# A change to a kernel

A Trainium2 kernel in raw Bass. Each change is traced through the code before it is run; then its result is given, and at the end why.

## The inputs

From the reference program:

~~~python
D_MODEL = 1024
BATCH = 1
SEQ = 512
DEPTH = 2
DEC_BATCH = 8
DEC_SEQ = 4
PAST_LEN = 4096
PAGE_SIZE = 128
CHUNK = 128
A_HEADS = 4
D_A = D_MODEL // 2
A_HEAD_DIM = D_A // A_HEADS
POOL_WINDOWS = (2, 4, 8, 16)
B_GROUPS = len(POOL_WINDOWS)
D_B = D_MODEL // 2
B_GROUP_DIM = D_B // B_GROUPS
POOL_HIST = max(POOL_WINDOWS) - 1
D_C = D_MODEL // 2
CONV_C = 31
D_D = D_MODEL // 2
CONV_D = 3
N_MEM = 256
MEM_HEADS = 4
MEM_HEAD_DIM = D_MODEL // MEM_HEADS
N_GROUPS = 4
EXPERTS_PER_GROUP = 4
N_EXPERTS = N_GROUPS * EXPERTS_PER_GROUP
TOP_K_INNER = 2
D_EXPERT = 512
DN_ALPHA = (2 * DEPTH) ** 0.25
DN_BETA = (8 * DEPTH) ** -0.25
N_EVEN = (DEPTH + 1) // 2
N_ODD = DEPTH // 2
LN_EPS = 1e-5
kernel_name = 'hybrid_gmlp_pool_conformer_shortconv_hmoe_step'
~~~

The reference program's inputs, by name, type and shape:

~~~text
x_prompt: float32 [1, 512, 1024]
x_sample: float32 [8, 4, 1024]
cache_mem_k: float32 [2, 8, 256, 4, 256]
cache_mem_v: float32 [2, 8, 256, 4, 256]
state_pool: float32 [1, 8, 15, 512]
state_conv_c: float32 [1, 8, 30, 512]
state_conv_d: float32 [1, 8, 2, 512]
mem_prompt: float32 [1, 256, 1024]
w_in_ab: float32 [1, 1024, 1536]
ln_v_g: float32 [1, 512]
ln_v_b: float32 [1, 512]
w_spatial: float32 [1, 4, 128, 128]
b_spatial: float32 [1, 4, 128]
w_pool: float32 [1, 4, 128, 128]
pool_scale: float32 [1, 512]
w_out_ab: float32 [1, 1024, 1024]
w_in_cd: float32 [1, 1024, 2560]
conv_c_w: float32 [1, 31, 512]
conv_c_b: float32 [1, 512]
ln_c_g: float32 [1, 512]
ln_c_b: float32 [1, 512]
conv_d_w: float32 [1, 3, 512]
w_out_cd: float32 [1, 1024, 1024]
w_q: float32 [2, 1024, 1024]
w_k: float32 [2, 1024, 1024]
w_v: float32 [2, 1024, 1024]
w_o: float32 [2, 1024, 1024]
w_group: float32 [2, 1024, 4]
b_group: float32 [2, 4]
w_router: float32 [2, 1024, 16]
b_router: float32 [2, 16]
w_gate: float32 [2, 16, 1024, 512]
w_up: float32 [2, 16, 1024, 512]
w_down: float32 [2, 16, 512, 1024]
ln_g: float32 [2, 3, 1024]
ln_b: float32 [2, 3, 1024]
~~~

## The kernel

This version passes the check below. Parts that the changes do not touch are left out, as marked.

~~~python
from contextlib import ExitStack
import concourse.bass as bass
from concourse import mybir
ALU = mybir.AluOpType
ACT = mybir.ActivationFunctionType
AX = mybir.AxisListType.X
F32 = mybir.dt.float32
F32R = mybir.dt.float32r
BF16 = mybir.dt.bfloat16
U32 = mybir.dt.uint32
I32 = mybir.dt.int32
P = 128
def trunk_kernel(nc, a, outs):
    D = a["x_prompt"].shape[2]
    SEQ = a["x_prompt"].shape[1]
    NB, TS = a["x_sample"].shape[0], a["x_sample"].shape[1]
    DEPTH = a["w_q"].shape[0]
    NMEM = a["mem_prompt"].shape[1]
# ... lines 19 to 26 left out
    KC = D // P
    G4 = HALF // P
    NS = NB * TS
    TOK = SEQ + NS
    TILES = SEQ // P + 1
    LASTT = TILES - 1
    MT = NMEM // P
    MOVE = TOK // 2
    PB = MOVE - NS
# ... lines 36 to 44 left out
    UW = 2048
    ROUTE = GROUPS + EXPERTS
    assert (D, SEQ, NS, NMEM, FF, DEPTH, EXPERTS, HIST) == (1024, 512, 32, 256, 512, 2, 16, 15)
    (y_prompt, y_sample, o_memk, o_memv, o_pool_p, o_cc_p, o_cd_p, o_chunk, o_pool_s, o_cc_s, o_cd_s) = outs
    def rows(t):
# ... lines 50 to 57 stand in the diff
    def quarters_of(name):
        return SHORT_FIRST if name == "wout1" else range(4)
    UNITS, RAW, SPL, PLAIN = [], {}, {}, {}
    MOE_RAW, MOE_SPL = {}, {}
    count = {"raw": 0, "spl": 0, "plain": 0}
# ... lines 63 to 71 left out
    def plan(key, dst_split, src, wait_kv=False, pieces=1):
        RAW[key] = count["raw"]
# ... lines 74 to 76 left out
        (SPL if dst_split else PLAIN)[key] = count[kind]
        count[kind] += 1
        UNITS.append(("unit", key, src, wait_kv))
# ... lines 80 to 94 left out
    EARLY, EARLY_LANDED = {}, {"a": 0, "b": 0}
    def plan_early(key, src_ap, place, at, releases, group):
        EARLY_LANDED[group] += 16
        EARLY[key] = (place, at, group)
        UNITS.append(("early", key, src_ap.rearrange("(m p) n -> p m n", p=P), releases))
# ... lines 100 to 104 left out
    plan_rows("wk0", a["w_k"][0])
    plan_rows("wv0", a["w_v"][0])
    for l in range(DEPTH):
        if l:
            plan_memory(("mem", l), a["mem_prompt"][0])
# ... lines 110 to 136 left out
        for u in range(4):
# ... lines 138 to 141 left out
            plan_early((what, l, b), cache_of(l, what[0], b), "lo", slot, [], "b")
        EARLY_LANDED["first", l] = (EARLY_LANDED["a"], EARLY_LANDED["b"])
# ... lines 144 to 154 left out
        EARLY_LANDED["last", l] = (EARLY_LANDED["a"], EARLY_LANDED["b"])
# ... lines 156 to 162 left out
    for u in UNITS:
        if u[0] == "early":
            continue
        if u[0] == "unit":
            key = u[1]
            ring_release.append([(name, table[key] + 1) for name, table in (("rows_used", ROWS), ("lo_made", SPL), ("plain_used", PLAIN))
                                 if key in table])
# ... lines 170 to 174 left out
    def share(semaphore, stages):
        at = 0
        for name, n in stages:
            SHARED[name] = (semaphore, at)
            at += n
# ... lines 180 to 186 left out
    for name, n in LAYERED.items():
        stem, _, rest = name.partition("_")
        share(name, [(f"{stem}{l}_{rest}" if rest else f"{stem}{l}", n) for l in range(DEPTH)])
    for name, parts in (("routing_mm", ("lg{}_mm", "lg{}_tr", "rank{}_mm")), ("routed", ("member{}", "ranked{}", "slots{}", "listed{}")),
                        ("shifted", ("group{}_shift", "expert{}_shift")), ("exponential", ("group{}_exp", "expert{}_exp")),
                        ("only", ("q{}_only", "prob{}_only"))):
        share(name, [(part.format(l), 1) for l in range(DEPTH) for part in parts])
    for event in ("tr", "hi", "lo"):
        share("columns_" + event, [(f"{stage}_{event}", MT if stage in ("mem", "mem2") else 1 if stage == "xs" else TILES)
                                   for stage in ("mem", "x", "xs", "out0", "o0", "mem2", "moe0", "out1", "o1")
                                   if (stage != "mem2" or event != "lo") and (stage != "xs" or event == "lo")])
    share("kv_mm", [("kv_mm", MT), ("kv2_mm", MT)])
    N_SMALL = {0: 5 + NB, 1: 7}
    share("small_landed", [("small_landed0", 16 * N_SMALL[0]), ("small_landed1", 16 * N_SMALL[1])])
    share("small_tr", [("ws_tr", 1), ("hist_tr", 1)])
    for event in ("mv", "rstd"):
        share("norm_" + event, [(f"{stage}_{event}", TILES) for stage in ("v", "out0", "o0", "moe0", "c", "out1", "o1", "moe1")])
    for event in ("gain", "row"):
        share("norm_" + event, [(f"{stage}_{event}", TILES) for stage in ("v", "out0", "o0", "moe0", "out1", "o1", "moe1")])
    share("history", [(name, 1) for name in ("ws_copied", "hist_copied", "hist_zeroed", "hist1_copied")])
# ... lines 207 to 213 stand in the diff
    share("hist1_tr", [("hist1_tr", 1), ("taps_mm", 1)])
    share("glu_gate", [("glu_gate", 4), ("tap_diag", 12)])
    share("norm_res", [(f"{stage}_res", TILES) for stage in ("out0", "o0", "out1", "o1")])
    with ExitStack() as ctx:
# ... lines 218 to 220 left out
        def sig(name):
            name = SHARED.get(name, (name, 0))[0]
            if name not in SIGS:
                SIGS[name] = ctx.enter_context(nc.semaphore("s_" + name))
            return SIGS[name]
        def past(name):
            return SHARED.get(name, (name, 0))[1]
# ... lines 228 to 243 left out
        before = sb("before", [P, P], BF16)
# ... lines 245 to 254 left out
        b_rows_s = sb("b_rows_s", [NS, G4])
# ... lines 256 to 262 left out
        flat = sb("flat", [P, 2, G4, NS])
# ... lines 264 to 271 left out
        rt = sb("rt", [P, 8, TILES])
# ... lines 273 to 285 left out
        mem_rows = area(0, 2048, "p (m n) -> p m n", m=MT)
# ... lines 287 to 296 left out
        wsS = area(7274, 128, "p (g n) -> p g n", NS, g=G4)
        pool_rows = area(7402, 512, p=NB * HIST)
        z_tail = area(7914, 512, p=HIST)
        z_new = area(8426, 512, p=NS)
# ... lines 301 to 316 left out
        WINDOWS = NS * TAPS_C
# ... lines 318 to 358 left out
        A_, B_, C_, D_ = range(4)
        SCORE_BANK, VALUE_BANK = 0, 1
        IDLE_BANK, HIDDEN_BANK = 3, 6
        MIXED_PAIR = (D_, D_, A_, B_)
        def head_rows(hh):
            return slice(hh * NS, (hh + 1) * NS)
        def by_head(rows_of):
            return rows_of.rearrange("p c (h n) -> p c h n", h=HEADS)
        gated_samples = area(7402, G4 * NS, "p (k n) -> p k n", k=G4)
        x_samples = area(7402 + G4 * NS, KC * NS, "p (k n) -> p k n", k=KC)
        att_samples = area(9472, HD // P * P, "p (c n) -> p c n", c=HD // P)
        LAST_ORDER = (LASTT,) + tuple(range(LASTT))
        choice_diag = area(8448, 2 * LASTT * P, "p (t j n) -> p t j n", t=LASTT, j=2)
        sample_back = area(6400, 2 * D, "p (j n) -> p j n", p=NS, j=2)
# ... lines 373 to 377 left out
        def sample_columns(tag, k):
            if tag == "uv":
                return x_samples[:, k, :]
            if tag == "out0":
                return gated_samples[:, k, :] if k < G4 else pz[:, k - G4, cols(LASTT)]
            if tag == "out1":
# ... lines 384 to 390 left out
        def pair_chunks(i):
            return pair_flat(i).rearrange("p (k n) -> p k n", k=KC)
# ... lines 393 to 397 left out
        def cache_tile(key):
            if key in RAW:
                return raw[RAW[key] % RING][:, :]
            place, at, _ = EARLY[key]
            return {"hi": whi_rows, "lo": wlo_rows}[place][at][:, :] if place != "arena" else area(at, UW)
        def wait_cache(eng, key):
            if key in RAW:
                eng.wait_ge(sig(f"raw_landed{RAW[key] % RING}"), LANDED[RAW[key]])
            else:
                place, at, group = EARLY[key]
                first = key[0] == "ks" or key[2] < 2
                eng.wait_ge(sig("cache_" + group), past("cache_" + group) + EARLY_LANDED["first" if first else "last", key[1]]["ab".index(group)])
# ... lines 410 to 440 left out
        for n_, key_ in enumerate(("lnv", "out0", "o0", "moe0", "out1", "o1", "moe1")):
# ... lines 442 to 454 left out
        TAIL_SOURCES = ((HC, lambda g: gluT[:, g, CW - HC:CW]), (NS, lambda g: flat[:, 0, g, :]),
# ... lines 456 to 459 left out
        def again(l, name):
            return sig(f"again{l}_{name}")
        def again_slot(l, unit):
            if unit < 4:
                return raw[(MOE_RAW[l] + 6 * EXPERTS + unit) % RING][:, :]
            return whi_rows[(MOE_SPL[l] + 6 * EXPERTS + unit - 8) % RING][:, :]
        def again_gathered(l):
# ... lines 467 to 473 stand in the diff
                    _, key, src, wait_kv = u
                    if wait_kv:
                        if key[1]:
                            sp.wait_ge(sig("tails_stored"), 16 * (1 + NB + 2 * MT))
                        else:
                            for par in range(2):
                                sp.wait_ge(sig(f"kv_stored{par}"), 16 * MT)
                    wait_release(sp, i_raw)
# ... lines 482 to 487 stand in the diff
                    continue
                if u[0] == "early":
                    _, key, src, releases = u
                    for name, value in releases:
                        sp.wait_ge(sig(name), past(name) + value)
                    sp.dma_start(cache_tile(key).rearrange("p (m n) -> p m n", m=MT), src).then_inc(sig("cache_" + EARLY[key][2]), 16)
# ... lines 494 to 498 left out
                def expert_load(k, i, w, e):
                    slot = moe_slot(l, k)
                    if k < RING:
                        wait_release(sp, rb + k)
                    elif k == RING:
                        sp.wait_ge(sig(f"o{l}_mm"), past(f"o{l}_mm") + LASTT)
                    elif k == RING + 1:
                        sp.wait_ge(sig("plain_used"), PLAIN[("vs", l, NB - 1)] + 1)
                    else:
                        sp.wait_ge(sig("lo_made"), MOE_SPL[l] + k - MOE_RING + 1 + 12 * i)
# ... lines 509 to 512 left out
                    sp.dma_start(moe_raw[slot].rearrange("p (k n) -> p k n", k=src.shape[1]), src).then_inc(sig(f"raw_landed{slot}"), 16)
# ... lines 514 to 527 left out
                with sp.Fori(0, EXPERTS // 2 - 3) as i:
# ... lines 529 to 533 left out
                n = further_blocks(sp, l)
                def one_block(i):
                    e = sp.value_load(block_expert[0:1, i:i + 1] if isinstance(i, int) else block_expert[0:1, bass.ds(i, 1)], min_val=0, max_val=EXPERTS - 1)
                    for k, w in enumerate((w_gate, w_up, w_down)):
                        for q in range(2):
                            if k == 2:
                                if isinstance(i, int):
                                    sp.wait_ge(sig("split_used"), MOE_SPL[l] + 6 * EXPERTS - 3 + q)
                            elif isinstance(i, int):
                                wait_release(sp, i_raw + 2 * k + q)
                            elif k == q == 0:
                                sp.wait_ge(again(l, "used"), 1 + 6 * i)
                            src = w[q][bass.ds(e, 1)].rearrange("a p k n -> (a p) k n")
                            sp.dma_start(again_slot(l, 2 * k + q).rearrange("p (k n) -> p k n", k=src.shape[1]), src).then_inc(again(l, f"landed{k}"), 16)
                with sp.If(n > 0):
                    one_block(0)
                with sp.If(n > 1):
                    with sp.Fori(1, FURTHER) as i:
                        with sp.If(n > i):
                            one_block(i)
                if l < DEPTH - 1:
                    sp.wait_ge(again(l, "used"), 1 + 6 * n)
                else:
                    sp.wait_ge(sig("rows_ready"), past("rows_ready") + 1)
                    by_row = y_dram.rearrange("(j r) n -> r j n", j=2)
                    for t in LAST_ORDER:
                        if t == LASTT:
                            sp.dma_start(sample_back, by_row[SEQ:TOK]).then_inc(sig("samples_back"), 16)
                        else:
                            sp.dma_start(raw[t][:, :].rearrange("p (j n) -> p j n", j=2), by_row[t * P:(t + 1) * P]).then_inc(sig(f"raw_landed{t}"), 16)
        @block.tensor
        def _(pe):
            def to_columns(tag, t, m, source, ready):
                ready()
                if t >= 2:
                    pe.wait_ge(sig(tag + "_lo"), past(tag + "_lo") + t - 1)
                pair = pair_chunks(C_ + t % 2)
                for k in range(KC):
                    mm = pe.transpose(pair[:, k, 0:m], source[0:m, k * P:(k + 1) * P], ident[0:m, 0:m])
                mm.then_inc(sig(tag + "_tr"), 1)
            def row_product(tag, t, m, lhs_cols, pair, name, first, last, part=None):
                order = quarters_of(name)
                for q in part or order:
                    s = SPL[(name, q)]
                    if first:
                        pe.wait_ge(sig("hi_made"), s + 1)
                        pe.wait_ge(sig("lo_made"), s + 1)
                    for kk in range(2):
                        k = 2 * q + kk
                        for n, (x, w) in enumerate(((xhi, whi), (xlo, whi), (xhi, wlo))):
                            for half in range(2):
                                at = kk * 1024 + 512 * half
                                mm = pe.matmul(ps[0:m, 2 * pair + half, :], x[:, k, lhs_cols], w[s % RING][:, at:at + 512],
                                               start=(q == order[0] and kk == 0 and n == 0), stop=(q == order[-1] and kk == 1 and n == 2))
                    if last:
                        mm.then_inc(sig("split_used"), 1)
                if not last and (part is None or part[-1] == order[-1]):
                    mm.then_inc(sig(tag + "_mm"), 1)
# ... lines 592 to 647 left out
            def keep_clock(bank, n):
                for _ in range(n):
                    pe.matmul(ps[:, bank, 0:P], ident[:, :], ident[:, :], start=True, stop=True)
            def product_then_columns(tag, name, operands_ready, first_half, after_tile=None):
                def turned(n):
                    done = tile_at(tag, n)
                    to_columns(tag, n, rows(done), h[:, done, :], lambda: pe.wait_ge(sig(tag + "_row"), past(tag + "_row") + n + 1))
                for t in range(TILES + 1):
                    tile = tile_at(tag, t) if t < TILES else None
                    if t < TILES and (t or not odd(tag)):
# ... lines 658 to 660 left out
                        part = SHORT_FIRST[2:] if tag == "out1" and t < 2 else None
                        if tag == "out0" and t == 0:
                            row_product(tag, 0, P, cols(0), 0, name, True, False, (0, 1))
# ... lines 664 to 668 left out
                        elif t < LASTT:
                            row_product(tag, t, P, cols(tile), (t + odd(tag)) % 2, name, t == 0, False, part)
                        else:
                            quarters = tuple(quarters_of(name))
                            row_product(tag, t, P, cols(tile), (t + odd(tag)) % 2, name, False, True, quarters[:1])
                            turned(t - 2)
                            row_product(tag, t, P, cols(tile), (t + odd(tag)) % 2, name, False, True, quarters[1:])
                    if after_tile:
                        after_tile(t)
                    if t == TILES:
# ... lines 679 to 682 left out
                        if odd(tag):
                            keep_clock(IDLE_BANK, 11)
                    if t >= 1 and t != LASTT - 1:
                        turned(t - 1)
            def small_operands():
                pe.wait_ge(sig("small_landed0"), past("small_landed0") + 16 * N_SMALL[0])
                for g in range(G4):
                    mm = pe.transpose(ps[:, 4, g * P:(g + 1) * P], ws_rows[:, g, :], ident[:, :])
                mm.then_inc(sig("ws_tr"), 1)
# ... lines 692 to 715 stand in the diff
            for u in range(2):
                for o in range(2):
                    if 2 * u + o >= 2:
                        pe.wait_ge(sig("z_copied"), 2 * u + o - 1)
                    column_product("z", "wz", u, o, o)
            pe.wait_ge(sig("z_copied"), 4)
            def mix(n):
                tile = UV_AT[n]
                m = rows(tile)
# ... lines 725 to 736 left out
            def gated_columns(n):
                m = rows(UV_AT[n])
# ... lines 739 to 754 left out
            def last_rows_of_z():
# ... lines 756 to 759 left out
                for g in range(G4):
                    mm = pe.transpose(ps[0:NS, POOL_BANK + 1, g * P:(g + 1) * P], flat[:, 0, g, :], ident[:, :])
                mm.then_inc(sig("z_back"), 1)
            for t in range(TILES):
                if t >= 2:
                    pe.wait_ge(sig("uv_gelu"), t - 1)
                if t == 0:
                    pe.wait_ge(sig("xs_lo"), past("xs_lo") + 1)
                    sample_product("uv", "wuv", 0)
                else:
                    row_product("uv", t, P, cols(UV_AT[t]), t % 2, "wuv", t == 1, t == LASTT)
                if t == 0:
                    last_rows_of_z()
                else:
                    mix(t - 1)
                    if t == 1:
# ... lines 776 to 809 left out
            def attention(l):
                pe.wait_ge(sig(f"out{l}_hi"), past(f"out{l}_hi") + TILES)
                half_columns(f"q{l}", f"wq{l}", 1, lambda: pe.wait_ge(sig(f"out{l}_lo"), past(f"out{l}_lo") + TILES))
                def key_columns(key, n):
                    wait_cache(pe, key)
                    rows_ = cache_tile(key).rearrange("p (m n) -> p m n", m=MT)
                    for m in range(MT):
                        if n:
                            pe.wait_ge(sig(f"kt{l}_{'ab'[m]}"), past(f"kt{l}_{'ab'[m]}") + n)
                        pair = pair_chunks(C_ + m)
# ... lines 820 to 845 left out
                def prob_columns(t, m):
# ... lines 847 to 849 left out
                    pair = pair_chunks(C_)
# ... lines 851 to 853 left out
                def mixed_values(t):
# ... lines 855 to 859 left out
                    pair = pair_chunks(MIXED_PAIR[t])
# ... lines 861 to 892 left out
                for m in range(MT):
                    mm = pe.transpose(pair_chunks(C_)[:, m, :], prob[:, m * P:(m + 1) * P], ident[:, :])
# ... lines 895 to 909 left out
                row_product(f"o{l}", 0, P, cols(0), B_, f"wo{l}", True, False)
# ... lines 911 to 1083 left out
            def combine_columns(l):
# ... lines 1085 to 1090 left out
                if l == DEPTH - 1:
                    pe.wait_ge(sig(f"scaled{l}"), past(f"scaled{l}") + TILES)
                    halves = [slice(0, 512), slice(512, 1024)]
# ... lines 1094 to 1105 left out
                i = RAW[("mem", l + 1)]
                pe.wait_ge(sig(f"raw_landed{i % RING}"), LANDED[i])
                for m in range(MT):
                    for k in range(KC):
                        at = m * D + k * P
                        mm = pe.transpose(pair_chunks(C_ + m)[:, k, :], raw[i % RING][:, at:at + P], ident[:, :])
# ... lines 1112 to 1131 left out
                for t in range(TILES):
# ... lines 1133 to 1140 left out
                    to_columns(f"moe{l}", t, rows(t), h[:, t, :], lambda: pe.wait_ge(sig(f"moe{l}_row"), past(f"moe{l}_row") + t + 1))
            def conv_layer():
# ... lines 1143 to 1183 left out
                def short_half(t):
                    row_product("out1", t, rows(t), cols(t), t, "wout1", t == 0, False, SHORT_FIRST[:2])
# ... lines 1186 to 1188 left out
                def conv_rows(t):
                    if t >= 3:
                        pe.wait_ge(sig("c_norm"), t - 2)
                    for g in range(G4):
                        mm = pe.transpose(ps[0:rows(t), C_ROWS_BANK[t], g * P:(g + 1) * P], acc[:, g, cols(t)], ident[:, :])
                    mm.then_inc(sig("c_rows"), 1)
                def conv_columns(t):
                    m = rows(t)
# ... lines 1197 to 1231 left out
        def _(act):
            def make_hi(key):
                i, s = RAW[key], SPL[key]
                act.wait_ge(sig(f"raw_landed{i % RING}"), LANDED[i])
                if s >= RING:
                    act.wait_ge(sig("split_used"), s - RING + 1)
                act.activation(whi[s % RING][:, :], raw[i % RING][:, :], ACT.Copy).then_inc(sig("hi_made"), 1)
            def columns_hi(tag, t, m):
# ... lines 1240 to 1248 stand in the diff
            act.dma_start(pool_rows, a["state_pool"][0].rearrange("b i n -> (b i) n")).then_inc(small, 16)
            act.dma_start(wp, a["w_pool"][0].rearrange("g c d -> c g d")).then_inc(small, 16)
            with nc.allow_non_contiguous_dma(reason="a few hundred words, once"):
                act.dma_start(b_rows[:, :], a["b_spatial"][0].rearrange("g t -> t g")).then_inc(small, 16)
# ... lines 1253 to 1255 left out
            names = ("wk0", "wv0")
            n = 0
            for w, name in enumerate(names):
                for m in range(MT):
                    if m == 0:
                        act.wait_ge(sig("kv_mm"), w + 1)
                    else:
                        nxt = [(names[w + 1], q) for q in range(4)] if w < 1 else [("wz", 0), ("wz", 1)]
                        for key in nxt:
                            make_hi(key)
                        act.wait_ge(sig("split_used"), SPL[(name, 3)] + 1)
                    if n >= 2:
# ... lines 1268 to 1275 stand in the diff
            for u in range(2):
                for o in range(2):
                    j = 2 * u + o
                    wait_column(act, "z", "wz", u, o)
# ... lines 1280 to 1283 left out
                make_hi(("wuv", 2 + u))
# ... lines 1285 to 1293 left out
            def gated_hi(t):
                act.wait_ge(sig("a_tr"), t + 1)
                tile = UV_AT[t]
                act.activation(xhi[:, 0:G4, cols(tile)] if tile < LASTT else gated_samples,
                               ps[:, gated_bank(t), :].rearrange("p (g n) -> p g n", g=G4)[:, :, 0:rows(tile)],
                               ACT.Copy).then_inc(sig("a_hi"), 1)
            for t in range(TILES):
                if t == LASTT:
                    for q in range(4):
                        make_hi(("wout0", q))
# ... lines 1304 to 1308 left out
                else:
                    act.wait_ge(sig("ws_copied"), past("ws_copied") + 1)
# ... lines 1311 to 1314 left out
                else:
                    for g in (2, 3, 0, 1):
                        e = act.activation(uv[t % 2][0:NS, 256 * g:256 * g + 256], ps[head_rows(g), 2 * (t % 2), 0:256], ACT.Gelu_apprx_tanh)
                    e.then_inc(sig("uv_gelu"), 1)
                if t == 0:
# ... lines 1320 to 1322 left out
                    act.activation(z_new, ps[0:NS, POOL_BANK + 1, :], ACT.Copy).then_inc(sig("z_back_copied"), 1)
# ... lines 1324 to 1336 left out
            def out_columns(tag, next_units):
                for t in range(TILES):
                    if t == LASTT - 1:
                        for key in next_units[0:3]:
                            make_hi(key)
                    if t == LASTT:
                        make_hi(next_units[3])
                    columns_hi(tag, t, rows(tile_at(tag, t)))
            def key_copy(l, n):
# ... lines 1346 to 1354 left out
                act.activation(dst[:, :, 0:P], pair_chunks(C_), ACT.Copy).then_inc(sig(f"kt{l}_a"), 1)
            def attention(l):
# ... lines 1357 to 1379 left out
                for t in range(LASTT):
# ... lines 1381 to 1383 left out
                    act.activation(probT, pair_chunks(C_), ACT.Copy).then_inc(sig(f"pt{l}_copied"), 1)
# ... lines 1385 to 1390 left out
                    act.activation(xhi[:, :, cols(t)], pair_chunks(MIXED_PAIR[t]), ACT.Copy).then_inc(sig(f"att{l}_hi"), 1)
# ... lines 1392 to 1394 left out
                for q in range(4):
                    act.wait_ge(sig("plain_used"), PLAIN[("vs", l, 2 + q)] + 1)
                    make_hi((f"wo{l}", q))
                act.wait_ge(sig(f"os{l}_tr"), past(f"os{l}_tr") + 1)
                act.activation(att_samples, pair_chunks(C_)[:, 0:HD // P, :], ACT.Copy).then_inc(sig(f"att{l}_hi"), 1)
# ... lines 1400 to 1404 left out
            def router(l):
# ... lines 1406 to 1412 left out
                act.activation(rt[:, 5, :], rt[:, 4, :], ACT.Exp).then_inc(sig(f"expert{l}_exp"), 1)
                act.wait_ge(sig("h_stored"), 16 * TILES * (l + 1))
                act.wait_ge(sig(f"o{l}_tr"), past(f"o{l}_tr") + TILES)
                for t in range(TILES):
                    act.activation(h[0:rows(t), t, :], h[0:rows(t), t, :], ACT.Copy, scale=ALPHA).then_inc(sig(f"scaled{l}"), 1)
            def experts(l):
                def gathered_hi(c, i):
                    n = c + 2 * i
                    act.wait_ge(sig(f"xg{l}_tr"), past(f"xg{l}_tr") + n + 1)
                    act.activation(xgT_hi, pair_chunks(C_), ACT.Copy).then_inc(sig(f"xg{l}_hi"), 1)
# ... lines 1423 to 1488 left out
            def conv_layer():
                for g in range(G4):
# ... lines 1491 to 1496 left out
                    make_hi(("wcx", g))
                for g in range(G4):
# ... lines 1499 to 1504 left out
                    make_hi(("wgb", g) if g < 2 else ("wout1", SHORT_FIRST[g - 2]))
                for q in SHORT_FIRST[2:]:
                    make_hi(("wout1", q))
# ... lines 1508 to 1513 left out
                for n, (m, _) in enumerate(TAIL_SOURCES):
# ... lines 1515 to 1522 left out
                for t in range(TILES):
                    m = rows(t)
# ... lines 1525 to 1533 left out
            for l in range(DEPTH):
# ... lines 1535 to 1538 left out
                for t in range(TILES):
# ... lines 1540 to 1542 left out
                    columns_hi(f"o{l}", t, rows(tile_at(f"o{l}", t)))
# ... lines 1544 to 1553 left out
                for m in range(MT):
                    act.wait_ge(sig("mem2_tr"), past("mem2_tr") + m + 1)
                    act.activation(memT[:, :, m * P:(m + 1) * P], pair_chunks(C_ + m), ACT.Copy).then_inc(sig("mem2_hi"), 1)
# ... lines 1557 to 1572 left out
                for t in range(TILES):
                    if t == 3:
                        memory_rows(1, "wv1", o_memv)
                        for g in range(G4):
                            make_hi(("wglu", g))
# ... lines 1578 to 1580 left out
                    columns_hi(f"moe{l}", t, rows(t))
        @block.vector
        def _(dve):
            link = chained(dve, "dve_chain")
            def make_lo(key):
                i, s = RAW[key], SPL[key]
                dve.wait_ge(sig("hi_made"), s + 1)
                dve.tensor_tensor(wlo[s % RING][:, :], raw[i % RING][:, :], whi[s % RING][:, :].bitcast(F32), ALU.subtract).then_inc(sig("lo_made"), 1)
            def lo_of(out, full, hi):
                return dve.tensor_tensor(out, full, hi.bitcast(F32), ALU.subtract)
            def columns_lo(tag, t, m):
                dve.wait_ge(sig(tag + "_hi"), past(tag + "_hi") + t + 1)
                at = tile_at(tag, t) * P
                lo_of(xlo[:, :, at:at + m], pair_chunks(C_ + t % 2)[:, :, 0:m], xhi[:, :, at:at + m]).then_inc(sig(tag + "_lo"), 1)
# ... lines 1595 to 1602 left out
                dve.wait_ge(sig(tag + "_mv"), past(tag + "_mv") + t + 1)
                dve.scalar_tensor_tensor(out, src, mv[0:m, t, 0:1], gain, ALU.subtract, ALU.mult).then_inc(sig(tag + "_gain"), 1)
            def add_bias(tag, t, m, out, bias):
                dve.wait_ge(sig(tag + "_gain"), past(tag + "_gain") + t + 1)
# ... lines 1607 to 1615 stand in the diff
            dve.wait_ge(sig("ws_tr"), past("ws_tr") + 1)
            dve.tensor_copy(wsT, ps[:, 4, :].rearrange("p (g n) -> p g n", g=G4)).then_inc(sig("ws_copied"), 1)
            dve.wait_ge(sig("hist_tr"), past("hist_tr") + 1)
            for g in range(G4):
                ins = dve.tensor_copy(zT[:, g, ZW:ZL].rearrange("p (b s) -> p b s", b=NB)[:, :, 0:HIST],
# ... lines 1621 to 1631 stand in the diff
                cur = zT[:, g, :]
                for lev in range(g + 1):
                    d, new = 2 ** lev, zsum[lev % 2]
                    first = 2 ** (lev + 1) - 1
# ... lines 1636 to 1647 left out
            def gate(t):
# ... lines 1649 to 1651 left out
                m, bias = rows(UV_AT[t]), b_rows if UV_AT[t] < LASTT else b_rows_s
# ... lines 1653 to 1660 left out
            dve.wait_ge(sig("consts"), 10)
            link(dve.reciprocal(inv_count[:, :], inv_count[:, :]))
            for t in range(TILES):
                m = rows(UV_AT[t])
                v = uv[t % 2][0:m, 512:1024]
                if t == LASTT:
                    make_lo(("wout0", 0))
                    make_lo(("wout0", 1))
                    gate(t - 1)
                    pooled_lo(0)
                    make_lo(("wout0", 2))
# ... lines 1672 to 1681 left out
                else:
                    make_lo(("wout0", 3))
# ... lines 1684 to 1696 left out
            def residual_norm(tag, t, psum_ready):
                tile = tile_at(tag, t)
                m = rows(tile)
# ... lines 1700 to 1713 left out
            def out_norm(tag, name, first_lo, later_lo, last_lo):
                for t in range(TILES):
# ... lines 1716 to 1718 left out
                    if tag == "out0":
                        rest_of_mix(t)
                    if t >= 1:
                        columns_lo(tag, t - 1, rows(tile_at(tag, t - 1)))
                later_lo()
                columns_lo(tag, LASTT, rows(tile_at(tag, LASTT)))
                last_lo()
            def key_copy(l, n):
                key = ("k", l) if n == 0 else ("ks", l, n - 1)
                dst = KT[n % 2]
                dve.wait_ge(sig("plain_used"), PLAIN[key] + 1)
# ... lines 1730 to 1733 left out
                dve.tensor_copy(dst[:, :, P:2 * P], pair_chunks(D_)).then_inc(sig(f"kt{l}_b"), 1)
            def attention(l):
# ... lines 1736 to 1756 left out
                for t in range(LASTT):
# ... lines 1758 to 1762 left out
                    lo_of(xlo[:, :, cols(t)], pair_chunks(MIXED_PAIR[t]), xhi[:, :, cols(t)]).then_inc(sig(f"att{l}_lo"), 1)
# ... lines 1764 to 1777 left out
                columns, only = by_head(pair_chunks(C_)[:, 0:MT, :]), p_only.rearrange("p (h m) b n -> p m h b n", h=HEADS)
# ... lines 1779 to 1791 left out
            def router(l):
# ... lines 1793 to 1827 left out
                dve.tensor_tensor(rt[:, 4, :], rt[:, 3, :], rt[:, 2, :], ALU.subtract).then_inc(sig(f"expert{l}_shift"), 1)
            def weights_and_slots(l):
# ... lines 1830 to 1836 left out
                dve.tensor_tensor(rw[:, :, 1], rt[:, 5, :], rw[:, :, 0], ALU.mult).then_inc(sig(f"slots{l}"), 1)
            def experts(l):
# ... lines 1839 to 1859 left out
                def gathered_lo(c, i):
                    n = c + 2 * i
                    dve.wait_ge(sig(f"xg{l}_hi"), past(f"xg{l}_hi") + n + 1)
                    lo_of(xgT_lo, pair_chunks(C_), xgT_hi).then_inc(sig(f"xg{l}_lo"), 1)
# ... lines 1864 to 1965 left out
            def further_copy(l, i):
                dve.wait_ge(again(l, "tr"), 1 + 2 * i)
                dve.tensor_copy(rowsT, pair_chunks(C_)[:, :, 0:BLK]).then_inc(again(l, "copied"), 1)
# ... lines 1969 to 2033 left out
            def conv_layer():
# ... lines 2035 to 2044 left out
                dve.tensor_copy(rt[:, 7, :], rt[:, 0, :]).then_inc(sig("hist1_copied"), 1)
# ... lines 2046 to 2075 left out
                def to_sequences(dst, width, hist, pair, gate, name):
# ... lines 2077 to 2080 left out
                    dve.tensor_copy(rt[:, 7, :], rt[:, 0, :]).then_inc(sig(name), 1)
# ... lines 2082 to 2165 left out
        def _(pool):
            link = chained(pool, "pool_chain")
            consts = sig("consts")
            link(pool.memset(ident[:, :], 0.0))
            pool.affine_select(out=ident[:, :], in_=ident[:, :], compare_op=ALU.not_equal, fill=1.0, base=0,
                               pattern=[[-1, P]], channel_multiplier=1).then_inc(consts, 1)
            link(pool.memset(before[:, :], 1.0))
            pool.affine_select(out=before[:, :], in_=before[:, :], compare_op=ALU.is_gt, fill=0.0, base=0,
                               pattern=[[1, P]], channel_multiplier=-1).then_inc(consts, 1)
            pool.memset(ones[:, :], 1.0).then_inc(consts, 1)
# ... lines 2176 to 2181 left out
            pool.iota(iota[:, :], pattern=[[1, P + 1]], base=0, channel_multiplier=0, allow_small_or_imprecise_dtypes=True).then_inc(consts, 1)
            link(pool.memset(nobody[:, :], 0.0))
            pool.memset(nobody[0:1, 0:1], float(NOBODY))
            pool.memset(nobody[0:1, 2:3], float(NOBODY)).then_inc(consts, 1)
            for i in range(2):
                pool.iota(tok3[i][:, :, 0], pattern=[[P, TILES]], base=-NOBODY, channel_multiplier=0, allow_small_or_imprecise_dtypes=True)
                pool.iota(tok3[i][:, :, 1], pattern=[[0, TILES]], base=0, channel_multiplier=1, allow_small_or_imprecise_dtypes=True).then_inc(consts, 1)
            pool.iota(inv_count[:, :], pattern=[[1, HIST + 1]], base=1, channel_multiplier=0, allow_small_or_imprecise_dtypes=True).then_inc(consts, 1)
# ... lines 2190 to 2192 left out
            pool.memset(minus_half[:, :], -0.5).then_inc(consts, 1)
            link(pool.memset(valid[:, :], 1.0))
            pool.affine_select(out=valid[:, LASTT:TILES], in_=valid[:, LASTT:TILES], compare_op=ALU.is_ge, fill=0.0, base=NS - 1,
                               pattern=[[0, 1]], channel_multiplier=-1).then_inc(consts, 1)
# ... lines 2197 to 2206 left out
            for out in (o_memk, o_memv):
# ... lines 2208 to 2211 left out
                if n == MT:
                    pool.wait_ge(sig("ws_copied"), past("ws_copied") + 1)
# ... lines 2214 to 2223 left out
            for t in range(TILES):
                reciprocal_deviation("v", t, rows(UV_AT[t]))
                if t == 0:
                    pool.wait_ge(sig("v_row"), past("v_row") + 1)
                    pool.dma_start(o_chunk[0].rearrange("b t n -> (b t) n"), uv[0][0:NS, 512:1024]).then_inc(sig("stored"), 16)
# ... lines 2229 to 2239 left out
            def store_rows(tag, n):
                tile = tile_at(tag, n)
                pool.wait_ge(sig(tag + "_row"), past(tag + "_row") + n + 1)
                pool.dma_start(h_dram[tile * P:tile * P + rows(tile), :], h[0:rows(tile), tile, :]).then_inc(sig("h_stored"), 16)
# ... lines 2244 to 2312 left out
            def combine(l):
# ... lines 2314 to 2317 left out
                if l == DEPTH - 1:
                    pool.wait_ge(sig("marked"), 2 * DEPTH * EXPERTS)
                    pool.tensor_tensor(wait_mark[:, 0:1], minus_half[0:1, :], minus_half[0:1, :], ALU.add).then_inc(sig("rows_ready"), 1)
                    for n in range(TILES + 1):
                        if n < TILES:
                            reciprocal_deviation(tag, n, rows(LAST_ORDER[n]))
                        if n:
# ... lines 2325 to 2327 left out
                            pool.dma_start(out, h[0:rows(t), t, :]).then_inc(sig("stored"), 16)
# ... lines 2329 to 2409 left out
~~~

## The check

Each version is built for the chip and then run in the instruction-level simulator with its race detector on. The run must end, and the outputs must be finite and agree with the reference within bounds. A version can fail by a data race, a semaphore race, a deadlock, NaN or inf, wrong values, a read of memory that it has not written, or a refusal by the build. The simulator fills memory that was never written with NaN and refuses most reads of bytes that still belong to an earlier tile.

## Change 1, to the kernel above

~~~diff
--- before.py
+++ after.py
@@ -50,8 +50,9 @@
         return P if t < LASTT else NS
     TILE_AT = tuple(range(LASTT - 1)) + (LASTT, LASTT - 1)
     UV_AT = (LASTT,) + tuple(range(LASTT))
+    X_AT = tuple(range(MT, TILES)) + tuple(range(MT))
     def tile_at(tag, n):
-        return TILE_AT[n] if tag[:-1] in ("out", "o") else n
+        return TILE_AT[n] if tag[:-1] in ("out", "o") else X_AT[n] if tag == "x" else n
     def cols(t):
         return slice(t * P, t * P + rows(t))
     SHORT_FIRST = (2, 3, 0, 1)
@@ -207,7 +208,6 @@
     share("z_copied", [("z_copied", 4), ("b_copied", G4)])
     share("z_back", [("z_back", 2), ("b_mm", G4)])
     share("early_a", [("mem_landed", 16), ("cache_a", EARLY_LANDED["a"])])
-    share("early_b", [("x_landed", 32), ("cache_b", EARLY_LANDED["b"])])
     share("tails_tr", [("tails_tr", 4), ("rows_summed", LASTT)])
     share("flat_ready", [("flat_ready", 2), ("rows_ready", 1)])
     share("early_b", [("x_landed", 32), ("cache_b", EARLY_LANDED["b"]), ("samples_back", 16)])
@@ -467,7 +467,6 @@
             return xg[0][0:BLK, :]
         @block.sync
         def _(sp):
-            sp.dma_start(mem_rows, a["mem_prompt"][0].rearrange("(m p) n -> p m n", p=P)).then_inc(sig("mem_landed"), 16)
             i_raw = 0
             for u in UNITS:
                 if u[0] == "unit":
@@ -482,6 +481,8 @@
                     for dst, part in src(raw[i_raw % RING][:, :]):
                         sp.dma_start(dst, part).then_inc(sig(f"raw_landed{i_raw % RING}"), 16)
                     i_raw += 1
+                    if key == ("wk0", 0):
+                        sp.dma_start(mem_rows, a["mem_prompt"][0].rearrange("(m p) n -> p m n", p=P)).then_inc(sig("mem_landed"), 16)
                     if key == ("wk0", 3):
                         sp.dma_start(h[:, 0:LASTT, :], a["x_prompt"][0].rearrange("(t p) n -> p t n", p=P)).then_inc(sig("x_landed"), 16)
                         sp.dma_start(h[0:NS, LASTT, :], a["x_sample"].rearrange("b t n -> (b t) n")).then_inc(sig("x_landed"), 16)
@@ -692,24 +693,36 @@
                 for g in range(G4):
                     mm = pe.transpose(ps[:, 5, g * P:g * P + NB * HIST], pool_rows[:, g * P:(g + 1) * P], ident[0:NB * HIST, 0:NB * HIST])
                 mm.then_inc(sig("hist_tr"), 1)
-            pe.wait_ge(sig("consts"), 10)
+            pe.wait_ge(sig("consts"), 1)
+            keep_clock(IDLE_BANK, 10)
             for m in range(MT):
                 to_columns("mem", m, P, mem_rows[:, m, :], lambda: pe.wait_ge(sig("mem_landed"), 16))
-            pe.wait_ge(sig("mem_hi"), past("mem_hi") + MT)
-            pe.wait_ge(sig("mem_lo"), past("mem_lo") + MT)
+            def x_columns(t):
+                tile = tile_at("x", t)
+                to_columns("x", t, rows(tile), h[:, tile, :], lambda: pe.wait_ge(sig("x_landed"), past("x_landed") + 32))
             n = 0
             for name in ("wk0", "wv0"):
                 if name == "wv0":
                     small_operands()
                 for m in range(MT):
+                    if name == "wk0":
+                        pe.wait_ge(sig("mem_hi"), past("mem_hi") + m + 1)
+                        pe.wait_ge(sig("mem_lo"), past("mem_lo") + m + 1)
                     if n >= 2:
                         pe.wait_ge(sig("kv_copied"), n - 1)
-                    row_product("kv", m, P, slice(m * P, m * P + P), n % 2, name, m == 0, m == MT - 1)
+                    last_rows = n == 2 * MT - 1
+                    row_product("kv", m, P, slice(m * P, m * P + P), n % 2, name, m == 0, m == MT - 1, (0, 1) if last_rows else None)
+                    if n == 2 * MT - 2:
+                        pe.wait_ge(sig("ws_copied"), past("ws_copied") + 1)
+                        pe.wait_ge(sig("hist_copied"), past("hist_copied") + 1)
+                        x_columns(0)
+                        x_columns(1)
+                    if last_rows:
+                        x_columns(2)
+                        row_product("kv", m, P, slice(m * P, m * P + P), n % 2, name, False, True, (2, 3))
                     n += 1
-            pe.wait_ge(sig("ws_copied"), past("ws_copied") + 1)
-            pe.wait_ge(sig("hist_copied"), past("hist_copied") + 1)
-            for t in range(TILES):
-                to_columns("x", t, rows(t), h[:, t, :], lambda: pe.wait_ge(sig("x_landed"), 32))
+            x_columns(3)
+            x_columns(4)
             pe.wait_ge(sig("x_hi"), past("x_hi") + TILES)
             pe.wait_ge(sig("x_lo"), past("x_lo") + TILES)
             pe.wait_ge(sig("kv_copied"), 2 * MT)
@@ -1240,9 +1253,10 @@
                 act.wait_ge(sig(tag + "_tr"), past(tag + "_tr") + t + 1)
                 at = tile_at(tag, t) * P
                 act.activation(xhi[:, :, at:at + m], pair_chunks(C_ + t % 2)[:, :, 0:m], ACT.Copy).then_inc(sig(tag + "_hi"), 1)
+            make_hi(("wk0", 0))
             for m in range(MT):
                 columns_hi("mem", m, P)
-            for q in range(4):
+            for q in range(1, 4):
                 make_hi(("wk0", q))
             small = sig("small_landed0")
             act.dma_start(ws_rows, a["w_spatial"][0].rearrange("g t s -> t g s")).then_inc(small, 16)
@@ -1268,8 +1282,11 @@
                         act.wait_ge(sig(f"kv_stored{n % 2}"), 16 * (n // 2))
                     act.activation(kv_rows[n % 2], pair_flat(n % 2), ACT.Copy).then_inc(sig("kv_copied"), 1)
                     n += 1
-            for t in range(TILES):
-                columns_hi("x", t, rows(t))
+                    if n == 2 * MT - 1:
+                        for t in range(3):
+                            columns_hi("x", t, rows(tile_at("x", t)))
+            for t in range(3, TILES):
+                columns_hi("x", t, rows(tile_at("x", t)))
             for u in range(2):
                 make_hi(("wuv", u))
             act.wait_ge(sig("hist_zeroed"), past("hist_zeroed") + 1)
@@ -1607,9 +1624,10 @@
                 dve.wait_ge(sig(tag + "_rstd"), past(tag + "_rstd") + t + 1)
                 row = sig("last_row") if tag == LAST_NORM else sig(tag + "_row")
                 dve.scalar_tensor_tensor(out, out, rstd[0:m, t:t + 1], bias, ALU.mult, ALU.add).then_inc(row, 1)
+            make_lo(("wk0", 0))
             for m in range(MT):
                 columns_lo("mem", m, P)
-            for q in range(4):
+            for q in range(1, 4):
                 make_lo(("wk0", q))
             for q in range(4):
                 make_lo(("wv0", q))
@@ -1621,11 +1639,16 @@
                                       ps[:, 5, g * P:g * P + NB * HIST].rearrange("p (b s) -> p b s", b=NB))
             ins.then_inc(sig("hist_copied"), 1)
             dve.memset(zT[:, :, 0:HIST], 0.0).then_inc(sig("hist_zeroed"), 1)
+            for t in range(3):
+                if tile_at("x", t) == LASTT:
+                    dve.wait_ge(sig("x_hi"), past("x_hi") + t + 1)
+                    dve.tensor_copy(x_samples, pair_chunks(C_ + t % 2)[:, :, 0:NS])
+                columns_lo("x", t, rows(tile_at("x", t)))
             for u in range(2):
                 make_lo(("wz", u))
-            for t in range(TILES):
-                columns_lo("x", t, rows(t))
-            dve.tensor_copy(x_samples, pair_chunks(C_ + LASTT % 2)[:, :, 0:NS]).then_inc(sig("xs_lo"), 1)
+            for t in range(3, TILES):
+                columns_lo("x", t, rows(tile_at("x", t)))
+            dve.tensor_copy(rt[:, 7, :], rt[:, 0, :]).then_inc(sig("xs_lo"), 1)
             for u in range(4):
                 make_lo(("wuv", u))
             def pool_group(g):
~~~

### Trace

1. Hunks in the diff's order.
 - Planning: `X_AT` with MT=2, TILES=5 is (2,3,4,0,1), and `tile_at("x", n)` uses it.
 - The first of two `share("early_b", ...)` lines goes.
 - Sync: the `mem_rows` load moves behind unit ("wk0",0).
 - Tensor: `consts` wait 10 becomes 1; ten matmuls go to bank 3; `mem_hi`/`mem_lo` waits are per tile; x transposes move into the kv products; the last product is split in quarters (0,1) and (2,3).
 - Scalar: `make_hi(("wk0",0))` comes first; x tiles 0 to 2 of the order come before the last kv copy.
 - Vector: the same order for lo; `x_samples` is copied at t=2; a copy `rt[:, 7, :]` from `rt[:, 0, :]` carries `xs_lo`.

2. Does the removed share alter a base? `SHARED[name] = (semaphore, at)` is overwritten by the later line, which gives x_landed 0 and cache_b 32. The same values remain, and the added `past("x_landed")` is 0. Closed.

3. Is `mem_landed` still reached? Sync issues wk0 quarter 0, then `mem_rows`. Scalar first runs `make_hi(("wk0",0))`, which needs only that first raw unit, then waits `mem_tr`. Vector's `make_lo` waits only `hi_made` 1. No circle.

4. Is `consts` >= 1 enough? The first increment on the pool queue is on the `affine_select` that finishes `ident`. The mem, ws, history and x transposes and `keep_clock` read only `ident`. Vector has its own `dve.wait_ge(sig("consts"), 10)` before `inv_count`. Later readers of `before` and `ones` are in left-out lines, and nothing printed shows one early. Bank 3 belongs to kv pair 1, which starts at n=1 with start=True on the same queue. Closed as far as printed.

5. Do the per-tile memory waits cover the operands? For wk0, m=0 reads columns 0..127 after mem_hi 1 and mem_lo 1; m=1 reads 128..255 after both reach 2. The m=1 transpose is in pair D (banks 6,7) and the product n=0 in banks 0,1. `small_operands` writes banks 4,5 only after m=1 has waited mem_lo 2, so pair C has been read. Closed.

6. Does the split product keep its flags? n=3 has first=False, last=True. Part (0,1) has start only at q=0, kk=0, n=0; part (2,3) has start False and stop at q=3. Each quarter increments `split_used` once, four in all. `kv_mm` is not incremented when last is True, as before. The transposes between the parts write pair C, other banks than pair B. By the Trainium skill's PSUM page a transpose or first matmul clears bits of its own bank only. Closed.

7. Can x columns overwrite memory columns that kv still reads? Order positions 0,1,2 are tiles 2,3,4, so `xhi`/`xlo` columns 256..543. The kv products read 0..255. Positions 3,4 are tiles 0,1. Scalar writes them after its n=3 iteration, which waits `split_used` for (wv0,3). Vector's lo waits the matching x_hi. Closed.

8. Is there a circle of waits?
 - Tensor finishes n=2, waits ws_copied and hist_copied, and issues x 0 and 1. Vector reaches those two after the wv0 lo work, whose hi work Scalar makes in its wk0 m=1 trip.
 - n=3 waits `kv_copied` 2. Scalar copies n=2 on kv_mm's count, then takes x hi 0, 1, 2.
 - Tensor runs part (0,1), then position 2 waits x_lo 1, which Vector gives after x_hi 1. It transposes, Scalar gets x_tr 3, and part (2,3) needs only operands already made.
 - Position 3 waits x_lo 2, position 4 waits x_lo 3. Vector reaches x_lo 3 before its wz lo work.
 - Scalar then makes wz hi and waits `split_used` for (wv0,3).
 No circle appears.

9. Is pair C freed too early for the sample tile? Vector waits x_hi 3, copies pair C into `x_samples`, then `columns_lo` at t=2 increments x_lo to 3. Tensor's position 4 writes pair C only after that 3. The VectorE queue is strict FIFO by the Trainium skill's PSUM page, and the later increment follows the copy there. `C_ + 2 % 2` is C, the right pair. Scalar's read is ordered by x_hi. Closed.

10. Does `x_samples` overwrite live bytes? It starts at 7402+128=7530 and holds 256 words, to 7786, inside `pool_rows` (7402..7914). The tensor reads of `pool_rows` end at `hist_tr`, which Vector waits for before `hist_copied`. Any other reader is in left-out lines. Closed on the printed lines.

11. Does `xs_lo` need its own instruction, and what does it read? `columns_lo` shares mem 2, x 5, xs 1, so xs_lo is the eighth increment; it comes after x_lo 5 on the same queue. The count is right. The instruction is `dve.tensor_copy(rt[:, 7, :], rt[:, 0, :])`. Who has written `rt[:, 0, :]`? `rt = sb("rt", [P, 8, TILES])` is scratch. The printed writes to it (slots 4, 5, 7) are in `router`, `weights_and_slots` and the conv stage. The router follows attention, far later than the x columns. The two existing copies of this form stand in `conv_layer`, after router 0 has run.

12. Could an earlier write exist? Before this instruction the Vector queue holds the mem, wk0, wv0, ws, history, memset of `zT`, x and wz work, and no write to `rt`. The printed pool setup fills `ident`, `before`, `ones`, `iota`, `nobody`, `tok3`, `inv_count`, `minus_half` and `valid`, not `rt`. Lines 2176 to 2181 and 2190 to 2192 are left out; the verdict rests on the printed ones. Vector also has no `consts` wait before the copy, and Tensor now waits only for 1, so a hidden pool write would not be ordered by `consts` either.

13. What does the read meet? P by TILES words that are still the NaN fill. The copy's result is never used, so the outputs would remain right, but the check counts a read of unwritten memory as a failure. The instruction runs on every schedule.

14. Weighing. The reordering of banks, columns and counts holds. The one fault met is the carrier of `xs_lo`, which copies router scratch before any router has written it. It is certain on every schedule unless an unprinted line initialises `rt`. The forecast is a read of never-written memory at that copy, near the start of the run; a NaN report would be the other name for it.

Verdict before the run: it reads memory that it has not written, or goes out of bounds (chance of passing: 24 in 100).

### Result

The version read memory that it had not written, or went out of bounds.

~~~text
RuntimeError: Attempt to read data for sbuf tensor rt (id: 60) accessed memory that's uninitialized
~~~

## Trying a fix

Step 11 of the trace found this fault. The message's `rt` is the source of `dve.tensor_copy(rt[:, 7, :], rt[:, 0, :])`, the line that carries `xs_lo`. A repair needs an eighth count on that semaphore from an instruction that reads nothing; a memset of slot 7 supplies it in place.

~~~diff
--- before.py
+++ after.py
@@ -1649,5 +1649,5 @@
             for t in range(3, TILES):
                 columns_lo("x", t, rows(tile_at("x", t)))
-            dve.tensor_copy(rt[:, 7, :], rt[:, 0, :]).then_inc(sig("xs_lo"), 1)
+            dve.memset(rt[:, 7, :], 0.0).then_inc(sig("xs_lo"), 1)
             for u in range(4):
                 make_lo(("wuv", u))
~~~

The memset has no source, so the unwritten read goes away. It writes the same slot 7 at the same place in the Vector queue, so `xs_lo` stays the eighth increment, after the copy into `x_samples` and after all five x counts. No space or count changes. The remaining risk is a fault hidden behind the first, such as an unprinted reader of `pool_rows` that meets the earlier `x_samples` write; the printed lines show none. Chance of passing: 84 in 100.

The patched version passed the check.

The pass confirms that the memset removes the refused read and leaves the counts on `xs_lo` enough; it was not run on a chip. It cures the fault and gives up nothing of the reordering. "A repair needs an eighth count" is false: TensorE already waits for `past("x_lo") + TILES`, and the sample copy precedes the third of those increments on VectorE. The eighth count could therefore go, provided that TensorE's wait on `xs_lo` and its place in the `columns_lo` share go with it; with those lines kept, the count has to come from somewhere. The run met no unprinted reader of `pool_rows` as a hidden fault.

## Why change 1 failed

The rule that decides the case comes from the check: a VectorE copy's read of SBUF that was never written is refused, whether or not the result is used. Before the change, `xs_lo` stood on `dve.tensor_copy(x_samples, ...)` itself, whose source was the pair that TensorE's transposes had just filled, so no extra instruction and no extra source were needed.

On a chip (not run) the copy would likely only move stale words into slot 7, so only the checker objects, provided no left-out line reads slot 7 before it is rewritten.

The trace in hindsight. The forecast was right. Steps 11 to 13 decided it, by asking who wrote the source of the new copy.

Step 11 has one false statement: the printed writes to `rt` "are in `router`, `weights_and_slots` and the conv stage". The printed line of `weights_and_slots` writes `rw[:, :, 1]` and reads `rt[:, 5, :]`; the printed writes are slots 4 and 5 in the router and slot 7 in `conv_layer`.

Step 12 left open whether unprinted lines initialise `rt`; the message settles that none had filled all of what this copy read. Step 13's "The copy's result is never used" rested on left-out lines, as did the other readers in steps 4 and 10. The patched version keeps the reordering, which supports the closures of steps 2 to 10 in the simulator.

To carry over. When a change moves a semaphore increment onto a new dummy copy, check that the copy's source has been written at that point in the program, even if the same dummy copy is fine at a later stage; then check whether an increment already waited for, later on the same queue than the real work, makes it unnecessary.
